# A change to a kernel

A Trainium2 kernel in raw Bass. Each change is traced through the code before it is run; then its result is given, and at the end why.

## The inputs

From the reference program:

~~~python
D_MODEL = 1024
BATCH = 1
SEQ = 256
DEPTH = 2
GRID_W = 64
HEAD_DIM = 64
NA_HEADS = (D_MODEL // 2) // HEAD_DIM
GQA_Q_HEADS = (D_MODEL // 2) // HEAD_DIM
GQA_KV_HEADS = GQA_Q_HEADS // 4
NA_KH_MAX = 8
NA_KW = 16
ROPE_THETA = 10000.0
Q_BLOCK = 128
NA_WIDTH = NA_HEADS * HEAD_DIM
GQA_WIDTH = GQA_Q_HEADS * HEAD_DIM
KV_WIDTH = GQA_KV_HEADS * HEAD_DIM
MIX_WIDTH = NA_WIDTH + GQA_WIDTH
IN_SPLITS = [NA_WIDTH, NA_WIDTH, NA_WIDTH, GQA_WIDTH, KV_WIDTH, KV_WIDTH]
IN_WIDTH = sum(IN_SPLITS)
IN_SPLIT_POINTS = [int(p) for p in np.cumsum(IN_SPLITS)[:-1]]
MEM_LEN = 256
MEM_HEADS = 4
MEM_HEAD_DIM = 128
MEM_WIDTH = MEM_HEADS * MEM_HEAD_DIM
D_FF = ((8 * D_MODEL // 3 + 127) // 128) * 128
CONV_W = 3
EPS = 1e-6
NEG_INF = -1e30
SSD_HEADS = 16
SSD_HEAD_DIM = 64
SSD_WIDTH = SSD_HEADS * SSD_HEAD_DIM
SSD_GROUPS = 4
SSD_STATE = 128
CONV_K = 4
SSD_CHUNK = 128
CONV_DIM = SSD_WIDTH + 2 * SSD_GROUPS * SSD_STATE
ATT_HEADS = 16
ATT_HEAD_DIM = 64
BAND_BLOCK = 128
def setup_inputs(seed=0):
    out = dict(first_inputs(seed))
    for name, value in second_inputs(seed + 1).items():
        if name != "x":
            out[name + "_2"] = value
    return out
def setup_inputs(seed=0):
    import zlib
    import numpy as np
    out = dict(_drawn_inputs(seed))
    spreads = {}
    factors = {'norm_mix': 4.271,
     'gqa_q_norm': 8.0,
     'gqa_k_norm': 8.0,
     'norm_mem_q': 8.0,
     'norm_mem_kv': 7.56,
     'ffn1_norm_2': 4.058,
     'd_skip_2': 37.256,
     'ssd_norm_2': 12.816,
     'q_norm_2': 22.08,
     'k_norm_2': 77.141,
     'ffn2_norm_2': 5.913,
     'conv_b_2': 3.253,
     'dt_bias_2': 2.711,
     'a_log_2': 3.3}
    for name, (base, spread) in spreads.items():
        noise = np.random.default_rng([zlib.crc32(name.encode()), seed]).standard_normal(out[name].shape)
        drawn = base * np.exp(spread * noise) if base else spread * noise
        out[name] = __import__('jax').numpy.asarray(drawn.astype(out[name].dtype))
    for name, factor in factors.items():
        out[name] = (out[name] * factor).astype(out[name].dtype)
    return out
~~~

## The kernel

This version passes the check below. Parts that the changes do not touch are left out, as marked.

~~~python
from contextlib import ExitStack
import numpy as np
import concourse.bass as bass
from concourse import mybir
F32 = mybir.dt.float32
FR = mybir.dt.float32r
I32 = mybir.dt.int32
ALU = mybir.AluOpType
ACT = mybir.ActivationFunctionType
AX = mybir.AxisListType
DEPTH = 2
S = 256
KD = 8
FF = 22
# ... lines 15 to 17 left out
AHEAD = 3
NEG = -1e30
C_ID, C_GAIN, C_COS, C_SIN, C_GR, C_KS, C_LC, C_CA, C_BL, C_ONE, C_HD = 0, 128, 160, 288, 416, 672, 800, 1184, 1568, 1570, 1572
C_N = 1588
P_MIX, P_MQ, P_MKV, P_FFN, P_CW, P_CB, P_QN, P_KN = 0, 8, 16, 24, 32, 164, 208, 209
# ... lines 23 to 37 left out
    def then_inc(self, sig, *keys):
        sig.n += sig.step
        for k in keys:
            sig.at[k] = sig.n
        if self.ins is not None:
            self.ins.then_inc(sig.sem, sig.step)
class Queue:
# ... lines 45 to 47 left out
    def wait_ge(self, sig, key=None):
        if self.eng is None:
            return
        v = sig.n if key is None else sig.at[key]
        if v > self.reached.get(sig.name, 0):
            self.reached[sig.name] = v
            self.eng.wait_ge(sig.sem, v)
    def dma(self, dst, src):
        return Issued(self.eng and self.eng.dma_start(dst, src))
    def mm(self, o, l, r, first, last, share=False):
        return Issued(self.eng and self.eng.matmul(o, l, r, start=first, stop=last, skip_group_check=share))
    def turn(self, o, i, ident):
        return Issued(self.eng and self.eng.transpose(o, i, ident))
    def act(self, f, o, i, scale=1.0, bias=0.0, acc=None):
        if self.eng is None:
            return Issued(None)
        if f is ACT.Copy:
            return Issued(self.eng.activation(o, i, f, scale=scale))
        if acc is None:
            return Issued(self.eng.activation(o, i, f, bias=bias, scale=scale))
        return Issued(self.eng.activation(o, i, f, bias=bias, scale=scale, accum_out=acc))
    def tt(self, o, a, b, op):
        return Issued(self.eng and self.eng.tensor_tensor(o, a, b, op))
    def ts(self, o, a, s1, s2, o0, o1=None):
        if self.eng is None:
            return Issued(None)
        if o1 is None:
            return Issued(self.eng.tensor_scalar(o, a, s1, None, o0))
        return Issued(self.eng.tensor_scalar(o, a, s1, s2, o0, o1))
    def stt(self, o, a, s, b, o0, o1):
        return Issued(self.eng and self.eng.scalar_tensor_tensor(out=o, in0=a, scalar=s, in1=b, op0=o0, op1=o1))
# ... lines 79 to 81 left out
        return Issued(self.eng and self.eng.tensor_reduce(o, i, AX.X, ALU.max, negate=True))
# ... lines 83 to 86 left out
    def fill(self, o, v):
        return Issued(self.eng and self.eng.memset(o, v))
# ... lines 89 to 97 left out
        for _ in self.gen:
            pass
def build(nc, x, mem, wts, wdt, bias, par, cst, gf, out):
    with ExitStack() as ctx:
        def sb(name, shape, dt=F32):
            return ctx.enter_context(nc.sbuf_tensor(name, shape, dt))
        X = sb("X", [128, 2, 1024])
# ... lines 105 to 107 left out
        GH, GL = GX[:, 0, :, :], GX[:, 1, :, :]
# ... lines 109 to 111 left out
        TMP = sb("TMP", [128, 5144])
        SQ = sb("SQ", [128, 4, 256])
        SS = sb("SS", [128, 16])
        M = sb("M", [128, 12288])
        CST = sb("CST", [128, C_N])
        PAR = sb("PAR", [128, P_N])
        RB = sb("RB", [128, S])
# ... lines 119 to 126 left out
        def signal(name, step=1):
            signals.append(Signal(name, step))
            return signals[-1]
# ... lines 130 to 135 left out
        tile, summed, spread, scored, turned, weighed, ssd = (
            signal(n) for n in ("tile", "summed", "spread", "scored", "turned", "weighed", "ssd"))
        hi, ahi, squared, aout, exped, ready = (
            signal(n) for n in ("hi", "ahi", "squared", "aout", "exped", "ready"))
        lo, alo, xnew, dout, small, added, made = (
            signal(n) for n in ("lo", "alo", "xnew", "dout", "small", "added", "made"))
        tabled, scaled = signal("tabled"), signal("scaled")
# ... lines 143 to 148 stand in the diff
        WT, SCB, TRB, OB, STB = (0, 1, 2), (3, 4), (5,), (6,), (7,)
        def cc(a, n):
            return CST[:, a:a + n]
        def col(a):
            return CST[:, C_GAIN + a:C_GAIN + a + 1] if a < P_CW else PAR[:, a:a + 1]
        def smc(a, n):
            return SM[:, a:a + n]
        ident = cc(C_ID, 128)
        def bank(key):
            return PS[BANK[key]]
        def halves_of(side):
            return HX if side == 0 else GX[:, :, 14:22, :]
        def H(side, k):
            h, _, o = SIDES[side]
            return h[:, o + k, :]
        def Lw(side, k):
            _, l, o = SIDES[side]
            return l[:, o + k, :]
# ... lines 167 to 202 left out
        def conv_t(i):
            return TMP[:, i % 8 * 520:i % 8 * 520 + 520]
# ... lines 205 to 211 left out
        def junk(i):
            return TMP[:, 3072 + i % 2 * 512:3584 + i % 2 * 512]
        def gate_t(t):
            return TMP[:, t * 512:t * 512 + 512]
# ... lines 216 to 226 stand in the diff
        MEM_RATES = [2, 2, 2, 1, 1, 0, 1, 1, 2]
        DIL_RATES = [1, 1, 1] + [1, 1, 0] * 3 + [0, 1, 0] * 5
        PREP_RATES = [0, 0, 0] + [0, 1, 0] + [1, 1, 0] + [0, 0, 0] + [1, 0, 0] * 5
# ... lines 230 to 245 left out
        RX, RX2, RM = smc(480, 2), smc(482, 2), smc(484, 2)
        R1, FG = smc(486, 4), smc(1004, 8)
        SCQ = SM[:, 540:560].rearrange("p (t n) -> p t n", t=2)
        SCN, SCM = smc(560, 2), smc(562, 2)
        SCL = SM[:, 580:644].rearrange("p (t n) -> p t n", t=2)
# ... lines 251 to 257 left out
        DT, EA, ADT = smc(852, 32), smc(884, 16), smc(900, 32)
# ... lines 259 to 288 left out
        def gqa_heads(L):
            hs = []
            for h in range(8):
                g, m = h % 2, h // 2
                p0 = 64 * g
                hs.append(dict(q=[GQ[p0:p0 + 64, m, t * 128:t * 128 + 128] for t in range(2)],
                               k=[GK[p0:p0 + 64, :]] * 2,
                               scale=[SCQ[:, t, 2 * m + g:2 * m + g + 1] for t in range(2)], bias=None,
# ... lines 297 to 300 left out
        def mem_heads(L):
            hs = []
            for h in range(4):
                hs.append(dict(q=[MQ[:, h, t * 128:t * 128 + 128] for t in range(2)], k=[MK[:, h, :]] * 2,
                               scale=[SCM[:, t:t + 1] for t in range(2)], bias=None,
# ... lines 306 to 309 left out
        def dil_heads(L):
            hs = []
            for h in range(16):
                p0, m = 64 * (h % 2), h // 2
                hs.append(dict(q=[Q2[p0:p0 + 64, m, t * 128:t * 128 + 128] for t in range(2)],
                               k=[K2[p0:p0 + 64, m, 0:128], K2[p0:p0 + 64, m, :]],
                               scale=[SCL[:, t, 2 * place(m) + h % 2:2 * place(m) + h % 2 + 1] for t in range(2)],
# ... lines 317 to 325 left out
        def pe_program(e):
            holds, order, at = {}, list(range(8)), [0]
            def take(key, allowed):
                b = next(x for x in order if x in allowed)
                order.remove(b)
                order.append(b)
                old = holds.get(b)
                for by in (aout, dout, alo, xnew, made, joined):
                    if old in by.at:
                        e.wait_ge(by, old)
                holds[b], BANK[key] = key, b
                return PS[b]
            def low_of(key):
                return glo if key[0] == "g" else alo
            def turn_x(st, c, by, allowed=WHOLE):
                for k in (4 * c, 4 * c + 2):
                    ps = take(("xt", st, k // 2), allowed)
                    for i in range(4):
                        t, f = i % 2, k + i // 2
                        e.wait_ge(*by(c, t))
# ... lines 346 to 359 stand in the diff
                    h, o = at[0] // 8, at[0] % 8 * 128
                    e.wait_ge(lo, h)
                    e.wait_ge(low_of(made_by), made_by)
                    wh, wl = WH[:, h % HS, o:o + ncol], WL[:, h % HS, o:o + ncol]
                    last = i == len(acts) - 1
                    at[0] += ncol // 128
                    for t in range(2):
                        e.mm(ps[t], t_cols(ah, t), wh, i == 0, False)
                        e.mm(ps[t], t_cols(ah, t), wl, False, False)
                        m = e.mm(ps[t], t_cols(al, t), wh, False, last)
                        done = [(key, t)] if last else []
                        if t == 1 and at[0] % 8 == 0:
                            done.append(("half", h))
                        if done:
# ... lines 374 to 386 stand in the diff
                            e.wait_ge(lo, "first" if at[0] < 4 else h)
                            e.wait_ge(low_of(made_by), made_by)
                            wh, wl = WH[:, h % HS, o:o + 128], WL[:, h % HS, o:o + 128]
                            e.mm(ps[n], wh, ah, i == 0, False)
                            e.mm(ps[n], wh, al, False, False)
                            m = e.mm(ps[n], wl, ah, False, i == 7)
                            at[0] += 1
                            done = [keys[n]] if i == 7 else []
                            if at[0] % 8 == 0:
                                done.append(("half", h))
                            if done:
                                m.then_inc(tile, *done)
                        HALF[keys[n]] = h
            def fm_tile(key, acts, allowed=WHOLE):
                ps = take(key, allowed)[:, 0:S]
                for i, (ah, al, made_by) in enumerate(acts):
                    h, o = at[0] // 8, at[0] % 8 * 128
                    e.wait_ge(lo, h)
                    e.wait_ge(low_of(made_by), made_by)
                    wh, wl = WH[:, h % HS, o:o + 128], WL[:, h % HS, o:o + 128]
                    last = i == len(acts) - 1
                    e.mm(ps, wh, ah, i == 0, False)
                    e.mm(ps, wh, al, False, False)
                    m = e.mm(ps, wl, ah, False, last)
                    at[0] += 1
                    done = [key] if last else []
                    if at[0] % 8 == 0:
                        done.append(("half", h))
                    if done:
                        m.then_inc(tile, *done)
                HALF[key] = h
# ... lines 418 to 425 left out
            def fm_halves(key, acts, xs, allowed=WHOLE):
                ps = take(key, allowed)
                for i, (ah, _, made_by) in enumerate(acts):
                    last = i == len(acts) - 1
# ... lines 430 to 436 left out
            def fm_four_halves(keys, acts, xs, st, by):
                ps = [take(k, WHOLE + STB) for k in keys]
                HALF[keys[0], 0] = at[0] // 8
                for part in range(2):
                    for n in range(4):
                        if part == 0 and n == 2:
                            turn_x(st, 1, by, WHOLE + STB)
                        for i in range(4 * part, 4 * part + 4):
                            ah, _, made_by = acts[i]
# ... lines 446 to 451 left out
                        HALF[keys[n]] = h
            def acts_of(st, side):
                return [(H(side, k), Lw(side, k), (st, k)) for k in range(KD)]
# ... lines 455 to 461 stand in the diff
                put_over(("rb", st), [RX[:, t:t + 1].to_broadcast([128, 128]) for t in range(2)], allowed)
            def residual(name, acts, st=None, allowed=WHOLE, late=None, first=None):
                for c in range(2):
                    for i, _ in enumerate(tm_wide((name, c), acts, 512, allowed if c or first is None else first)):
                        if c == 1 and st is not None and i == turn_at(len(acts)):
# ... lines 467 to 532 left out
            def block1(L):
                side = 1 if L else 0
                mix = acts_of(("mix", L), side)
# ... lines 536 to 593 left out
                def onward():
                    acts = [(GH[:, m, :], GL[:, m, :], (("na", L), m)) for m in range(4)]
                    yield from residual(("wo1", L), acts, allowed=WT + STB)
                    acts = [(GH[:, m, :], GL[:, m, :], (("gqa", L), m)) for m in range(4, 8)]
# ... lines 598 to 605 left out
                def values():
                    yield from tm_wide(("mv", L), mkv, 512, WT)
                    acts = [(GH[:, m, :], GL[:, m, :], (("mem", L), m)) for m in range(2)]
                    yield from residual(("mo1", L), acts, allowed=WT)
                fill = Steps(values())
                run(attention(("mem", L), mem_heads(L), [256, 256], fill, MEM_RATES, two=False))
                fill.rest()
                acts = [(GH[:, m, :], GL[:, m, :], (("mem", L), m)) for m in range(2, 4)]
# ... lines 614 to 628 stand in the diff
                acts, xs = acts_of((f, L), side), halves_of(side)
                fm_four_halves([(f, L, "t", n) for n in range(4)], acts, xs, (f, L), by)
                spread_at = 5 if f == "f1" and L == 0 else 4
                for n in range(4, 2 * FF):
# ... lines 633 to 635 left out
                acts = [(*G(side, m), (f, L, "g", m)) for m in range(FF)]
                run(residual((f, L, "down"), acts, st))
            def block2(L):
# ... lines 639 to 643 left out
                mix, whole = acts_of(("mix2", L), side), acts_of(("wmix2", L), 1 - side)
                def turn_qk(b, q, allowed):
# ... lines 646 to 648 left out
                    else:
                        e.wait_ge(aout, ("qk", L, b))
# ... lines 651 to 664 left out
                def dt_turn():
                    ps = take(("dtt", L), (6, 7))
                    e.wait_ge(aout, ("dt", L))
# ... lines 668 to 671 left out
                def dt_sums():
# ... lines 673 to 679 left out
                    for t in range(2):
                        for o in (0, 32):
                            m = e.mm(ps[o:o + 16, t * 128:t * 128 + 128], ADT[:, t * 16:t * 16 + 16], cc(C_CA, 128), True,
                                     True)
                    m.then_inc(ssd, ("cumt", L))
# ... lines 685 to 693 stand in the diff
                    fm_tile(("xbc", L, n), whole, (2, 3, 4, 5))
                    next(wide_steps)
                    if n == 1:
# ... lines 697 to 706 left out
                def others():
# ... lines 708 to 711 left out
                    acts = [(GH[:, m, :], GL[:, m, :], (("dil", L), m)) for m in range(8)]
# ... lines 713 to 796 left out
                acts = [(GH[:, 8 + m, :], GL[:, 8 + m, :], ("yk", L, m)) for m in range(8)]
                free = tuple(b for b in (0, 1, 2, 7) if b not in [BANK[(("wa", L), 1), t] for t in range(2)])
# ... lines 799 to 804 left out
        def act_program(e):
# ... lines 806 to 816 left out
            def high_x(st, k, gain, side):
                e.wait_ge(turned, ("xt", st, k // 2))
                e.act(ACT.Copy, H(side, k), bank(("xt", st, k // 2))[:, k % 2 * 256:k % 2 * 256 + 256],
                      scale=gain).then_inc(ahi, (st, k))
            def squares(st, c, by, gained=False):
# ... lines 822 to 825 left out
                for t in range(2):
                    e.wait_ge(*by(c, t))
                    e.wait_ge(squared)
                    e.act(ACT.Square, junk(t), X[:, t, c * 512:c * 512 + 512],
                          acc=SS[:, 2 * t + c:2 * t + c + 1]).then_inc(squared, (st, c, t))
                if gained and c == 0:
                    gained_squares(c)
            def gained_squares(c):
                for t in range(2):
                    e.wait_ge(made, ("gx", c, t))
                    e.wait_ge(squared)
                    e.act(ACT.Square, junk(t), gate_t(t), acc=SS[:, 4 + 2 * t + c:5 + 2 * t + c]).then_inc(
                        squared, ("gx", c, t))
            def residual(name, n, st=None, gain=None, side=0, gained=False, late=None):
                for c in range(2):
                    for i in range(n):
                        highs(((name, c), i))
                        if c == 1 and i == turn_at(n) and st is not None:
                            if n > 4:
                                squares(st, 0, lambda c, t: (xnew, (name, c, t)), gained)
                            for k in range(4):
                                high_x(st, k, gain(k), side)
                        if c == 1 and i == n - 1 and n <= 4 and st is not None:
                            squares(st, 0, lambda c, t: (xnew, (name, c, t)), gained)
                        if c == 0 and late is not None and i in late:
                            late[i]()
# ... lines 852 to 857 stand in the diff
                    high_x(st, k, gain(k), side)
            def run(gen):
                for _ in gen:
                    pass
            def out(dst, key, scale=1.0):
                highs(key)
                e.wait_ge(tile, key)
                e.act(ACT.Copy, dst, bank(key)[:, 0:S], scale=scale).then_inc(aout, key)
            def values_out(key, dst, c0, rx_by):
                e.wait_ge(small, rx_by)
                for t in range(2):
                    e.wait_ge(tile, (key, t))
                    i = e.act(ACT.Copy, dst[:, t, c0:c0 + 512], bank((key, t))[:, :], scale=RX[:, t:t + 1])
                    if t == 0:
                        i.then_inc(aout, (key, 0))
                    else:
                        i.then_inc(aout, (key, 1), key)
# ... lines 875 to 935 left out
            def block1(L):
                side = 1 if L else 0
                pb = L * P1
# ... lines 939 to 1058 left out
                def values():
# ... lines 1060 to 1064 left out
                    for t in range(2):
                        e.wait_ge(tile, (("mv", L), t))
                        i = e.act(ACT.Copy, MV[:, t, :], bank((("mv", L), t))[:, :])
                        if t == 0:
                            i.then_inc(aout, (("mv", L), 0))
                        else:
                            i.then_inc(aout, (("mv", L), 1), ("mv", L))
# ... lines 1072 to 1077 left out
                run(residual(("mo2", L), 2, ("ffn", L), lambda k: col(pb + P_FFN + k), 0))
                rest_of_x(("ffn", L), lambda k: col(pb + P_FFN + k), 0, ("up", L, 0))
                def identity(n):
                    ch = n % 2 * FF + n // 2
                    key = ("up", L, n)
# ... lines 1083 to 1089 stand in the diff
                    else:
                        e.wait_ge(tile, key)
                        e.act(ACT.Identity, conv_c(n), bank(key)[:, 0:S], scale=w, bias=col(pb + P_CB + ch)).then_inc(
                            ready, ("id", L, n))
                def gate(p):
                    e.wait_ge(made, ("c", L, 2 * p))
                    c = conv_c(2 * p)
                    e.act(ACT.Silu, c, c).then_inc(ready, ("silu", L, 2 * p))
                def high(p):
# ... lines 1099 to 1115 stand in the diff
                        identity(d)
                    for p in pair_at(n, 0, 1):
                        gate(p)
                if L + 1 < DEPTH:
                    run(residual(("down", L), FF, ("mix", L + 1), lambda k: col(pb + P1 + P_MIX + k), 1))
# ... lines 1121 to 1124 left out
            def swiglu(f, L, side, gain, then=(), final=False):
                def rest(n):
                    key = (f, L, "t", n)
                    e.wait_ge(tile, key)
                    if n >= 12:
                        e.wait_ge(alo, (f, L, "g", n // 2 - 6))
                    e.act(ACT.Copy, pair_t(n), bank(key)[:, S:2 * S]).then_inc(aout, key)
                def gate(p):
                    e.wait_ge(gscaled, (f, L, "gate", p))
                    e.act(ACT.Silu, pair_t(2 * p), pair_t(2 * p)).then_inc(ready, (f, L, "silu", p))
                def high(p):
                    e.wait_ge(made, (f, L, "h", p))
                    e.act(ACT.Copy, G(side, p)[0], pair_t(2 * p + 1)).then_inc(ahi, (f, L, "g", p))
# ... lines 1138 to 1154 left out
            def block2(L):
                side = 0 if L else 1
                pb = DEPTH * P1 + L * P2
                def gain1(k):
                    return FG[:, k:k + 1] if L == 0 else col(pb + Q_F1 + k)
                def gain2(k):
                    return col(pb + Q_MIX + k)
# ... lines 1162 to 1165 left out
                def raw_out(b):
                    for t in range(2):
# ... lines 1168 to 1173 left out
                        if t == 0:
                            i.then_inc(aout, key)
                        else:
                            i.then_inc(aout, key, ("qk", L, b))
                def features(b, q):
                    key = ("qkt", L, b, q)
                    e.wait_ge(turned, key)
                    m = (0, 0, 4, 4)[b] + 2 * q
                    dst = (K2 if b in (1, 2) else Q2)[:, m:m + 2, :].rearrange("p m s -> p (m s)")
                    e.act(ACT.Copy, dst, bank(key)[:, :], scale=col(pb + (Q_KN if b in (1, 2) else Q_QN))).then_inc(
                        aout, key)
                def band(m):
                    key = ("xbc", L, m)
                    e.wait_ge(tile, key)
                    e.act(ACT.Identity, band_t(m), bank(key)[:, 0:S], scale=col(pb + Q_CW + m + 48),
                          bias=col(pb + Q_CB + m)).then_inc(ready, ("band", L, m))
                def silu(m):
                    e.wait_ge(made, ("taps", L, m))
                    e.act(ACT.Silu, XC[:, m, :], band_t(m)).then_inc(ready, ("xc", L, m))
                def behind(n):
                    if 1 <= n <= 16:
                        band(n - 1)
                    if n >= 3:
# ... lines 1197 to 1209 stand in the diff
                    if n in (0, 8):
                        raw_out(1 + n // 8)
                    behind(n)
                    if n == 2:
                        e.wait_ge(ssd, ("dt", L))
                        e.act(ACT.Copy, SQ[0:16, 3, :], bank(("dt", L))[0:16, 0:S]).then_inc(aout, ("dt", L))
                    if n == 5:
                        e.wait_ge(small, ("ab", L))
                        e.act(ACT.Exp, U_, AB_, scale=-1.0).then_inc(ready, ("u", L))
                        e.act(ACT.Exp, EA, PAR[:, pb + Q_AL:pb + Q_AL + 16]).then_inc(ready, ("ea", L))
                    if n in (6, 7):
                        features(0, n - 6)
                    if n == 10:
# ... lines 1223 to 1225 left out
                        i.then_inc(ready, ("cumt", L))
# ... lines 1227 to 1229 left out
                def z_tanh(m):
                    key = ("z", L, m)
                    if m >= 6:
                        e.wait_ge(dout, ("z", L, m - 6))
# ... lines 1234 to 1311 left out
        def dve_program(e):
            def lows(key):
                lows_to(min(HALF[key] + AHEAD, 2 * UNITS - 1))
            def lows_to(n):
                while e.half <= n:
                    h = e.half
                    e.wait_ge(hi, h)
                    e.tt(WL[:, h % HS, :], RAW[:, h % RAWS, :],
                         WH[:, h % HS, :].bitcast(F32), ALU.subtract).then_inc(lo, h)
                    e.half += 1
            def low_x(st, k, gain, side):
                e.wait_ge(ahi, (st, k | 1))
                i = e.stt(Lw(side, k), bank(("xt", st, k // 2))[:, k % 2 * 256:k % 2 * 256 + 256], gain,
                          H(side, k).bitcast(F32), ALU.mult, ALU.subtract)
                if k % 2 == 0:
# ... lines 1327 to 1332 stand in the diff
                e.ts(t.bitcast(I32), v.bitcast(I32), 1, None, ALU.arith_shift_right).then_inc(small)
                e.wait_ge(small)
                e.ts(y.bitcast(I32), t.bitcast(I32), -1.0, 1597463007.0, ALU.mult, ALU.add).then_inc(small)
                for _ in range(3):
# ... lines 1337 to 1339 left out
                    e.stt(t, t, -0.5, v, ALU.mult, ALU.mult).then_inc(small)
                    e.wait_ge(small)
                    e.stt(y, t, 1.5, y, ALU.add, ALU.mult).then_inc(small)
                e.wait_ge(small)
                return y
            def mean_square(o):
# ... lines 1346 to 1348 left out
                e.ts(smc(0, 2), smc(0, 2), 1.0 / 1024, EPS, ALU.mult, ALU.add).then_inc(small)
            def norm(st):
                e.wait_ge(squared, (st, 1, 1))
                mean_square(0)
                y = newton(2)
                e.stt(RX2, y, 1.0 / 64, y, ALU.mult, ALU.mult).then_inc(small)
                e.copy(RX, y).then_inc(small, ("rx", st))
# ... lines 1356 to 1374 left out
            def rms_over(st):
                e.wait_ge(spread, ("rb", st))
                e.copy(RB[:, :], bank(("rb", st))[:, 0:S]).then_inc(dout, ("rb", st))
            def gained_x(c):
# ... lines 1379 to 1381 left out
                for t in range(2):
                    if c == 1:
                        e.wait_ge(squared, ("gx", 0, t))
                    e.tt(gate_t(t), X[:, t, c * 512:c * 512 + 512], GF[:, c * 512:c * 512 + 512], ALU.mult).then_inc(
                        made, ("gx", c, t))
            def final_norm(st):
                e.wait_ge(squared, ("gx", 1, 1))
# ... lines 1389 to 1393 left out
                e.stt(smc(2, 2), smc(2, 2), 1.0 / 1024, R1[:, 2:4], ALU.mult, ALU.mult).then_inc(small)
                e.wait_ge(small)
                e.ts(smc(2, 2), smc(2, 2), EPS, None, ALU.add).then_inc(small)
                y = newton(4)
                e.copy(R1[:, 0:2], y[:, 0:2]).then_inc(small, "r1")
                e.tt(RX, y[:, 0:2], y[:, 2:4], ALU.mult).then_inc(small, ("rx", st))
            def settle(c, t):
# ... lines 1401 to 1412 stand in the diff
                        key = ((name, c), t)
                        xs = X[:, t, c * 512:c * 512 + 512]
                        e.wait_ge(tile, key)
                        e.wait_ge(xnew)
                        if scaled:
                            e.stt(xs, bank(key)[:, :], 0.5, xs, ALU.mult, ALU.add).then_inc(xnew, (name, c, t), key)
# ... lines 1419 to 1499 left out
            def block1(L):
                side = 1 if L else 0
                pb = L * P1
                def gain(k):
# ... lines 1504 to 1540 left out
                def rotate(out, tmp, src, cos, sin, heads, key):
# ... lines 1542 to 1546 left out
                    for h in range(2):
                        by = sin.rearrange("p (a r f) -> p a r f", a=2, r=2)[:, :, h, :]
# ... lines 1549 to 1648 left out
                def gain_f(k):
                    return col(pb + P_FFN + k)
                run(residual(("mo2", L), 2, ("ffn", L), gain_f, 0))
                lows_to(HALF[("up", L, 0), 0] + AHEAD)
# ... lines 1653 to 1667 stand in the diff
                        e.stt(c, u[:, 2:258], col(w + 88), c, ALU.mult, ALU.add).then_inc(made, ("c", L, n))
                    else:
                        ps = bank(key)
                        e.stt(c[:, 1:S], ps[:, 0:S - 1], col(w), c[:, 1:S], ALU.mult, ALU.add).then_inc(made)
                        e.wait_ge(made)
                        e.stt(c[:, 0:S - 1], ps[:, 1:S], col(w + 88), c[:, 0:S - 1], ALU.mult, ALU.add).then_inc(
                            made, ("c", L, n), key)
                def product(p):
                    c = conv_t(2 * p + 1)[:, 260:516]
                    e.wait_ge(ready, ("silu", L, 2 * p))
                    e.wait_ge(made, ("c", L, 2 * p + 1))
                    e.tt(c, conv_t(2 * p)[:, 260:516], c, ALU.mult).then_inc(made, ("gv", L, p))
                def scaled_tile(n):
                    key = ("up", L, n)
                    e.wait_ge(tile, key)
                    e.tt(conv_t(n)[:, 1:257], bank(key)[:, 0:S], RB[:, :], ALU.mult).then_inc(dout, key)
                e.wait_ge(edged, L)
                for n in range(2 * FF + 5):
                    if n < 2 * FF:
                        lows(("up", L, n))
# ... lines 1688 to 1698 stand in the diff
                        product(p)
                if L + 1 < DEPTH:
                    run(residual(("down", L), FF, ("mix", L + 1), lambda k: col(pb + P1 + P_MIX + k), 1))
                else:
                    run(residual(("down", L), FF, ("f1", 0), lambda k: FG[:, k:k + 1], 1, gained=True))
            def swiglu(f, L, side, gain, then=(), final=False):
                def join(n):
                    key, u = (f, L, "t", n), pair_t(n)
                    e.wait_ge(aout, key)
                    e.tt(u, u, bank(key)[:, 0:S], ALU.add).then_inc(joined, key)
# ... lines 1709 to 1712 left out
                def low(p):
                    gh, gl = G(side, p)
                    e.wait_ge(ahi, (f, L, "g", p))
                    e.tt(gl, pair_t(2 * p + 1), gh.bitcast(F32), ALU.subtract).then_inc(alo, (f, L, "g", p))
# ... lines 1717 to 1743 left out
            def block2(L):
                side = 0 if L else 1
                pb = DEPTH * P1 + L * P2
                def gain1(k):
                    return FG[:, k:k + 1] if L == 0 else col(pb + Q_F1 + k)
                def gain2(k):
                    return col(pb + Q_MIX + k)
                swiglu("f1", L, side, gain1, (("mix2", L), gain2, side), L == 0)
                lows_to(HALF[("qk", L, 0), 0] + AHEAD)
                for k in range(4, 8):
# ... lines 1754 to 1760 stand in the diff
                e.tt(WDL[:, :], WD[:, :], WDH[:, :].bitcast(F32), ALU.subtract).then_inc(made, ("wdl", L))
                def dt_in_tokens():
                    e.wait_ge(ssd, ("dtt", L))
# ... lines 1764 to 1768 left out
                    m.then_inc(dout, ("dtt", L))
                    e.wait_ge(dout)
                    e.stt(AB_, X_, -1.0, X_, ALU.mult, ALU.max).then_inc(small, ("ab", L))
                def dt_ratio():
                    e.wait_ge(ready, ("u", L))
                    e.ts(Z_, U_, 2.0, None, ALU.add).then_inc(small)
# ... lines 1775 to 1781 left out
                    e.ts(P_, Z2_, 1.0 / 17, None, ALU.mult).then_inc(small)
# ... lines 1783 to 1797 left out
                def dt_sums():
                    e.wait_ge(ssd, ("cum", L))
                    st = bank(("cum", L))
                    e.ts(NA_, st[:, 0:32], -1.0, None, ALU.mult).then_inc(small)
                    e.wait_ge(small)
                    e.tt(L0, st[:, 32:48], NA_[:, 0:16], ALU.add).then_inc(dout, ("cum", L))
                def taps(m):
                    key, c, w = ("xbc", L, m), band_t(m), pb + Q_CW + m
                    e.wait_ge(ready, ("band", L, m))
# ... lines 1807 to 1816 left out
                def sums(b):
                    for t in range(2):
                        e.wait_ge(squared, ("qk", L, b, t))
                        e.total(SUMS[:, t, 8 * b:8 * b + 8], sq_wide(t).rearrange("p (h d) -> p h d", h=8)).then_inc(
# ... lines 1821 to 1833 stand in the diff
                    lows(("xbc", L, n))
                    lows((("qk", L, 2 + n // 8), n % 8))
                    behind(n)
# ... lines 1837 to 1848 left out
                    if n == 11:
                        dt_sums()
                        e.wait_ge(ready, ("cumt", L))
                        e.tt(CUM[32:48, :], bank(("cumt", L))[32:48, 0:256], CUM[32:48, :].bitcast(F32),
                             ALU.subtract).then_inc(dout, ("cumt", L))
# ... lines 1854 to 1871 left out
                def prepared():
                    for b in range(4):
# ... lines 1874 to 1876 left out
                        for t in range(2):
                            dst = XD[:, t, b * 256:b * 256 + 256].rearrange("p (h d) -> p h d", h=4)
                            by = DT[:, t * 16 + 4 * b:t * 16 + 4 * b + 4].unsqueeze(2).to_broadcast([128, 4, 64])
# ... lines 1880 to 1989 left out
            def last_scales(L):
# ... lines 1991 to 1996 left out
                for t in range(2):
                    e.ts(SCL[:, t, 24:32], y3[:, t, :], RX[:, t:t + 1], 0.125, ALU.mult, ALU.mult).then_inc(
                        small, ("scl", L, 1))
            e.fill(SS[:, 12:13], 0.0).then_inc(made, "begun")
            e.fill(SQ[:, 0, :], 0.0).then_inc(made, "zeros")
# ... lines 2002 to 2009 left out
        def pool_program(e):
            def tables(L):
# ... lines 2012 to 2014 left out
                for b, (c, sn) in enumerate(((QC, QS), (KC, KS))):
                    g = cc(C_GR + 128 * L + 64 * b, 64)
                    e.tt(c, cos, g.unsqueeze(1).to_broadcast([128, 2, 64]), ALU.mult)
                    for h in range(2):
# ... lines 2019 to 2024 stand in the diff
                    e.wait_ge(small, (a, "den", j))
                    for t in range(2):
                        sl = keys_of(widths, t)
                        m = e.ts(exp_t(a, j)[:, sl], exp_t(a, j)[:, sl], den[:, t:t + 1], 1.0, ALU.mult, ALU.mult)
                    m.then_inc(scaled, (a, "p", j))
            for L in range(DEPTH):
# ... lines 2031 to 2036 left out
                divide(("gqa", L), 8, [256, 256])
                divide(("mem", L), 4, [256, 256])
                e.wait_ge(weighed, (("mem", L), 1))
# ... lines 2040 to 2045 stand in the diff
                    e.tt(gl, conv_t(2 * p + 1)[:, 260:516], gh.bitcast(F32), ALU.subtract).then_inc(glo, ("g", L, p))
            def swiglu(f, L):
                e.wait_ge(dout, ("rb", (f, L)))
                for p in range(FF + 1):
                    if p < FF:
                        a = pair_t(2 * p)
                        e.wait_ge(joined, (f, L, "t", 2 * p))
                        e.tt(a, a, RB[:, :], ALU.mult).then_inc(gscaled, (f, L, "gate", p))
                    if p >= 1:
                        a = pair_t(2 * p - 2)
                        e.wait_ge(ready, (f, L, "silu", p - 1))
# ... lines 2057 to 2062 stand in the diff
                    for q in range(2):
                        for t in range(2):
                            k = raw_t(b, t)[:, q * 256:q * 256 + 256].rearrange("p (h d) -> p h d", h=4)
                            o = 8 * b + 4 * q
                            by = SCL[:, t, o:o + 4].unsqueeze(2).to_broadcast([128, 4, 64])
# ... lines 2068 to 2070 left out
                for m in range(8):
                    y = XC[:, m, :]
                    e.wait_ge(dout, ("z", L, m))
                    e.wait_ge(dout, ("y", L, m))
                    e.tt(y, y, Z[:, m, :], ALU.mult).then_inc(gated, ("yz", L, m))
                swiglu("f2", L)
        def sp_program(e):
# ... lines 2078 to 2081 left out
            e.dma(X[:, :, 0:512], x[:, :, 0:512]).then_inc(x_in[0], 0)
# ... lines 2083 to 2123 left out
        def _(e):
            sp_program(Queue(e))
        @block.scalar
        def _(e):
            act_program(Queue(e))
        @block.vector
        def _(e):
            dve_program(Queue(e))
        @block.tensor
        def _(e):
            pe_program(Queue(e))
        @block.gpsimd
        def _(e):
# ... lines 2137 to 2148 left out
def weights(d):
    hs = []
    for l in range(DEPTH):
# ... lines 2152 to 2161 left out
        up = d["w_up"][l].reshape(1024, 2, FF, 128).transpose(0, 2, 1, 3).reshape(1024, -1)
# ... lines 2163 to 2262 left out
~~~

## The check

Each version is built for the chip and then run in the instruction-level simulator with its race detector on. The run must end, and the outputs must be finite and agree with the reference within bounds. A version can fail by a data race, a semaphore race, a deadlock, NaN or inf, wrong values, a read of memory that it has not written, or a refusal by the build. The simulator fills memory that was never written with NaN and refuses most reads of bytes that still belong to an earlier tile.

## Change 1, to the kernel above

~~~diff
--- before.py
+++ after.py
@@ -143,6 +143,7 @@
         joined, gscaled = signal("joined"), signal("gscaled")
         edged, glo = signal("edged"), signal("glo")
         gated = signal("gated")
+        widened = signal("widened")
         BANK, HALF = {}, {}
         SIDES = [(HH, HL, 0), (GH, GL, 14)]
         WHOLE = tuple(range(7))
@@ -216,11 +217,10 @@
         def pair_t(n):
             o = (1024, 1536, 2048, 2560, 4096, 4608)[n // 2 % 6] + n % 2 * 256
             return TMP[:, o:o + 256]
-        def even_t(st, c, t):
-            if st[0] == "wffn" and c == 1:
-                return SQ.rearrange("p k s -> p (k s)")[:, t * 512:t * 512 + 512]
-            o = (3120 if st[0] == "wffn" else 2048) + t * 512
-            return TMP[:, o:o + 512]
+        def xs_t(k):
+            return M[:, 6144 + k * 256:6400 + k * 256]
+        def xs_pair(q):
+            return M[:, 6144 + q * 512:6656 + q * 512]
         NA_RATES = [3, 3, 3] + [1, 1, 0] * 3 + [1, 1, 1]
         NA_PARTS = [3, 3, 3] + [1, 1, 1] + [1, 2, 1] * 2 + [1, 1, 1]
         GQA_RATES = [1, 1, 0] * 5
@@ -346,14 +346,6 @@
                         src = X[:, t, f * 128:f * 128 + 128]
                         m = e.turn(ps[:, i * 128:i * 128 + 128], src, ident)
                     m.then_inc(turned, ("xt", st, k // 2))
-            def turn_even(st, c, allowed=WHOLE):
-                for k in (4 * c, 4 * c + 2):
-                    ps = take(("xt", st, k // 2), allowed)
-                    for i in range(4):
-                        t, f = i % 2, k % 4 + i // 2
-                        e.wait_ge(ready if st[0] == "wffn" else made, (st, c, t))
-                        m = e.turn(ps[:, i * 128:i * 128 + 128], even_t(st, c, t)[:, f * 128:f * 128 + 128], ident)
-                    m.then_inc(turned, ("xt", st, k // 2))
             def tm_wide(key, acts, ncol, allowed=WHOLE):
                 ps = [take((key, t), allowed)[:, 0:ncol] for t in range(2)]
                 for i, (ah, al, made_by) in enumerate(acts):
@@ -374,13 +366,15 @@
                             m.then_inc(tile, *done)
                     HALF[key] = HALF[key, i] = h
                     yield
-            def fm_four(keys, acts, st, by, allowed=WHOLE):
+            def fm_four(keys, acts, st, by, allowed=WHOLE, over=None):
                 ps = [take(k, allowed)[:, 0:S] for k in keys]
                 HALF[keys[0], 0] = at[0] // 8
                 for part in range(2):
                     for n in range(4):
                         if part == 0 and n == (3 if st and st[0] in ("mq", "ffn") else 2) and st is not None:
                             turn_x(st, 1, by)
+                        if part == 1 and n == 3 and over is not None:
+                            rms_over(st, over)
                         for i in range(4 * part, 4 * part + 4):
                             ah, al, made_by = acts[i]
                             h, o = at[0] // 8, at[0] % 8 * 128
@@ -455,7 +449,7 @@
             def put_over(key, cols, allowed=WHOLE):
                 ps = take(key, allowed)
                 for t in range(2):
-                    m = e.mm(ps[:, t * 128:t * 128 + 128], cols[t], ident, True, True)
+                    m = e.turn(ps[:, t * 128:t * 128 + 128], cols[t], ident)
                 m.then_inc(spread, key)
             def rms_over(st, allowed=WHOLE):
                 e.wait_ge(small, ("rx", st))
@@ -614,15 +608,9 @@
                 run(residual(("mo2", L), acts, ("ffn", L), WHOLE + STB))
                 ffn, whole = acts_of(("ffn", L), 0), acts_of(("wffn", L), 1)
                 fm_four([("up", L, n) for n in range(4)], ffn, ("ffn", L), lambda c, t: (xnew, (("mo2", L), c, t)),
-                        WHOLE + STB)
-                free = tuple(b for b in WHOLE + STB if b not in [BANK["up", L, n] for n in range(4)])
-                turn_even(("wffn", L), 0, free)
-                rms_over(("ffn", L), free)
-                fm_tile(("up", L, 4), ffn, free)
-                turn_even(("wffn", L), 1, (BANK["rb", ("ffn", L)], BANK["up", L, 0]))
-                fm_tile(("up", L, 5), ffn, (BANK["up", L, 1],))
-                for n in range(6, 2 * FF):
-                    fm_tile(("up", L, n), whole)
+                        WHOLE + STB, WHOLE + STB)
+                for n in range(4, 2 * FF):
+                    fm_tile(("up", L, n), ffn if n < 8 else whole, WHOLE + STB)
                 acts = [(*G(1, m), ("g", L, m)) for m in range(FF)]
                 run(residual(("down", L), acts, ("mix", 1) if L == 0 else ("f1", 0)))
             def swiglu(f, L, side, by, st=None):
@@ -685,9 +673,10 @@
                 for i, _ in enumerate(tm_wide(("qk", L, 0), mix, 512, (0, 1, 2, 3, 4, 5))):
                     if i == 1:
                         turn_x(("mix2", L), 1, lambda c, t: (xnew, (("f1", L, "down"), c, t)), WHOLE + STB)
-                for i, _ in enumerate(tm_wide(("qk", L, 1), mix, 512, (6, 7))):
-                    if i in (1, 4):
-                        turn_even(("wmix2", L), i // 4, (0, 1, 2, 3, 4, 5))
+                    if i == 5:
+                        rms_over(("mix2", L), (0, 1, 2, 3, 4, 5))
+                for _ in tm_wide(("qk", L, 1), mix, 512, (6, 7)):
+                    pass
                 wide_steps = (s for b, banks in ((2, (0, 1)), (3, (6, 7)))
                               for s in tm_wide(("qk", L, b), mix, 512, banks))
                 for n in range(16):
@@ -852,6 +841,12 @@
                         yield
                 if st is not None:
                     squares(st, 1, lambda c, t: (xnew, (name, c, t)), gained)
+            def copies_x(st):
+                for q in range(4):
+                    e.act(ACT.Copy, xs_pair(q), bank(("xt", st, q))[:, :]).then_inc(aout, ("xt", st, q))
+            def high_whole(st, k, gain, side):
+                e.wait_ge(widened, (st, k // 2))
+                e.act(ACT.Copy, H(side, k), xs_t(k), scale=gain).then_inc(ahi, (st, k))
             def rest_of_x(st, gain, side, key):
                 highs_to(HALF[key, 0] + AHEAD)
                 for k in range(4, 8):
@@ -1083,7 +1078,7 @@
                     w = col(pb + P_CW + 44 + ch)
                     if n >= 8:
                         e.wait_ge(glo, ("g", L, (n - 8) // 2))
-                    if n < 6:
+                    if n < 8:
                         e.wait_ge(dout, key)
                         e.act(ACT.Identity, conv_c(n), conv_t(n)[:, 1:257], scale=w, bias=col(pb + P_CB + ch)).then_inc(
                             ready, ("id", L, n))
@@ -1099,17 +1094,13 @@
                     e.wait_ge(made, ("gv", L, p))
                     e.act(ACT.Copy, G(1, p)[0], conv_c(2 * p + 1)).then_inc(ahi, ("g", L, p))
                 highs(("up", L, 0))
-                e.wait_ge(small, ("rx", ("ffn", L)))
-                for c in range(2):
-                    for t in range(2):
-                        e.act(ACT.Copy, even_t(("wffn", L), c, t), X[:, t, c * 512:c * 512 + 512],
-                              scale=RX[:, t:t + 1]).then_inc(ready, (("wffn", L), c, t))
+                copies_x(("ffn", L))
                 for n in range(2 * FF + 5):
                     if n < 2 * FF:
                         highs(("up", L, n))
-                    if n in (1, 3):
-                        for k in range(2 * n - 2, 2 * n + 2):
-                            high_x(("wffn", L), k, col(pb + P_FFN + k), 1)
+                    if n in (5, 7):
+                        for k in range(2 * n - 10, 2 * n - 6):
+                            high_whole(("wffn", L), k, col(pb + P_FFN + k), 1)
                     for p in pair_at(n, 1, 2):
                         high(p)
                     for d in taps_at(n + 1):
@@ -1197,13 +1188,15 @@
                         silu(n - 3)
                 for i in range(KD):
                     highs((("qk", L, 0), i))
+                    if i == 2:
+                        copies_x(("mix2", L))
                 for i in range(KD):
                     highs((("qk", L, 1), i))
                     if i == 1:
                         raw_out(0)
-                    if i in (2, 5):
-                        for k in range(4 * (i // 3), 4 * (i // 3) + 4):
-                            high_x(("wmix2", L), k, gain2(k), 1 - side)
+                    if i in (5, 7):
+                        for k in range(2 * i - 10, 2 * i - 6):
+                            high_whole(("wmix2", L), k, gain2(k), 1 - side)
                 for n in range(16):
                     highs(("xbc", L, n))
                     highs((("qk", L, 2 + n // 8), n % 8))
@@ -1327,6 +1320,9 @@
                     i.then_inc(alo, (st, k))
                 else:
                     i.then_inc(alo, (st, k), ("xt", st, k // 2))
+            def low_whole(st, k, gain, side):
+                e.wait_ge(ahi, (st, k))
+                e.stt(Lw(side, k), xs_t(k), gain, H(side, k).bitcast(F32), ALU.mult, ALU.subtract).then_inc(alo, (st, k))
             def newton(n):
                 v, y, t = smc(0, n), smc(160, n), smc(320, n)
                 e.wait_ge(small)
@@ -1401,12 +1397,6 @@
                 xs = X[:, t, c * 512:c * 512 + 512]
                 e.stt(xs, xs, R1[:, t:t + 1], GF[:, c * 512:c * 512 + 512], ALU.mult, ALU.mult).then_inc(
                     xnew, ("settle", c, t))
-            def even(st, c):
-                if c == 1:
-                    e.wait_ge(turned, ("xt", st, 1))
-                for t in range(2):
-                    e.ts(even_t(st, c, t), X[:, t, c * 512:c * 512 + 512], RX[:, t:t + 1], None, ALU.mult).then_inc(
-                        made, (st, c, t))
             def residual(name, n, st=None, gain=None, side=0, gained=False, scaled=False, late=None, behind=False):
                 def update(c):
                     for t in range(2):
@@ -1653,15 +1643,16 @@
                 for k in range(4, 8):
                     low_x(("ffn", L), k, gain_f(k), 0)
                 norm(("ffn", L))
+                lows_to(HALF["up", L, 0] + AHEAD - 1)
+                rms_over(("ffn", L))
                 lows(("up", L, 0))
-                rms_over(("ffn", L))
                 e.wait_ge(dout)
                 def taps(n):
                     ch = n % 2 * FF + n // 2
                     key = ("up", L, n)
                     c, w = conv_t(n)[:, 260:516], pb + P_CW + ch
                     e.wait_ge(ready, ("id", L, n))
-                    if n < 6:
+                    if n < 8:
                         u = conv_t(n)
                         e.stt(c, u[:, 0:256], col(w), c, ALU.mult, ALU.add).then_inc(made)
                         e.wait_ge(made)
@@ -1688,11 +1679,13 @@
                     if n in (0, 2):
                         scaled_tile(n)
                         scaled_tile(n + 1)
-                    if n in (5, 6):
+                    if n in (5, 7):
+                        for k in range(2 * n - 10, 2 * n - 6):
+                            low_whole(("wffn", L), k, gain_f(k), 1)
+                    if 5 <= n <= 8:
                         scaled_tile(n - 1)
-                    if n in (1, 3):
-                        for k in range(2 * n - 2, 2 * n + 2):
-                            low_x(("wffn", L), k, gain_f(k), 1)
+                    if n == 8:
+                        e.wait_ge(edged, ("last", L))
                     for d in taps_at(n):
                         taps(d)
                     for p in pair_at(n, 1, 1):
@@ -1754,7 +1747,6 @@
                     low_x(("mix2", L), k, gain2(k), side)
                 norm(("mix2", L))
                 e.wait_ge(small)
-                even(("wmix2", L), 0)
                 if L == 0:
                     e.copy(HEAD[:, :], CST[:, C_HD:C_HD + 16]).then_inc(made, "head")
                 e.wait_ge(ready, ("wdh", L))
@@ -1821,13 +1813,13 @@
                             added, ("qk", L, b, t))
                 for i in range(KD):
                     lows((("qk", L, 0), i))
+                    if i == 5:
+                        rms_over(("mix2", L))
                 for i in range(KD):
                     lows((("qk", L, 1), i))
-                    if i == 2:
-                        even(("wmix2", L), 1)
-                    if i in (3, 6):
-                        for k in range(4 * (i // 6), 4 * (i // 6) + 4):
-                            low_x(("wmix2", L), k, gain2(k), 1 - side)
+                    if i in (5, 7):
+                        for k in range(2 * i - 10, 2 * i - 6):
+                            low_whole(("wmix2", L), k, gain2(k), 1 - side)
                     if i == 7:
                         sums(0)
                 for n in range(16):
@@ -2019,6 +2011,12 @@
                         gh = g.rearrange("p (a r f) -> p a r f", a=2, r=2)[:, :, 1 - h, :]
                         m = e.tt(halves(sn, h), halves(sin, h), gh.unsqueeze(1).to_broadcast([128, 2, 2, 16]), ALU.mult)
                 m.then_inc(tabled, L)
+            def widen(st, by):
+                e.wait_ge(dout, ("rb", st))
+                for q in range(4):
+                    e.wait_ge(aout, ("xt", st, q))
+                    x = xs_pair(q).rearrange("p (k s) -> p k s", k=2)
+                    e.tt(x, x, RB[:, :].unsqueeze(1).to_broadcast([128, 2, S]), ALU.mult).then_inc(widened, (by, q))
             def divide(a, n, widths):
                 for j in range(n):
                     den = smc(522 + 4 * (j % 4), 2)
@@ -2040,6 +2038,11 @@
                 for n in range(6):
                     m = e.fill(conv_t(n)[:, 0:258:257], 0.0)
                 m.then_inc(edged, L)
+                e.wait_ge(squared, (("ffn", L), 1, 1))
+                for n in range(6, 8):
+                    m = e.fill(conv_t(n)[:, 0:258:257], 0.0)
+                m.then_inc(edged, ("last", L))
+                widen(("ffn", L), ("wffn", L))
                 for p in range(FF):
                     gh, gl = G(1, p)
                     e.wait_ge(ahi, ("g", L, p))
@@ -2057,6 +2060,7 @@
                         e.tt(a, a, RB[:, :], ALU.mult).then_inc(gscaled, (f, L, "silu", p - 1))
             for L in range(DEPTH):
                 swiglu("f1", L)
+                widen(("mix2", L), ("wmix2", L))
                 e.wait_ge(small, ("scl", L, 0))
                 for b in (1, 2):
                     e.wait_ge(aout, ("qk", L, b))
~~~

### Trace

1. The hunks, in order.
- New signal `widened`.
- `even_t` gives way to `xs_t(k)` = M[6144+256k : 6400+256k] and `xs_pair(q)` = M[6144+512q : 6656+512q].
- PE: `turn_even` removed; `fm_four` gains `over`; `put_over` uses `turn`; "up" tiles 4..43 on `WHOLE + STB`, `whole` from n = 8; in block2 `rms_over(("mix2", L))` at i = 5 of ("qk", L, 0).
- ACT: new `copies_x` (PSUM "xt" banks to M, `aout`) and `high_whole`; `identity` limit 6 to 8; `copies_x` called for "ffn" and "mix2".
- DVE: new `low_whole`; `even` removed; `rms_over` moved ahead of `lows(("up", L, 0))`; `taps` limit 8; `scaled_tile` covers 4..7; wait on `edged` "last"; `rms_over(("mix2", L))` added.
- Pool: new `widen`; edge fill for `conv_t(6)`, `conv_t(7)`.

2. Who frees an "xt" bank? `take` runs `for by in (aout, dout, alo, xnew, made, joined): if old in by.at: e.wait_ge(by, old)`. Until now `low_x` released it with `i.then_inc(alo, (st, k), ("xt", st, k // 2))`. `copies_x` adds `then_inc(aout, ("xt", st, q))`, so the new holder waits for both readers, provided the key is in `aout.at`. The passing code uses the same lookup for keys set in `act_program`, and the new key is set there too. The consequence is that the PE cannot retake "xt" bank q until ACT has run copy q.

3. Does ACT read an "xt" bank beside DVE? `copies_x` has no wait: `e.act(ACT.Copy, xs_pair(q), bank(("xt", st, q))[:, :])`. Against the PE it is covered, since `high_x` earlier on the same queue waited `turned` for all four. Against DVE, `low_x` reads the same bank after `e.wait_ge(ahi, (st, k | 1))`, a wait built so that DVE reads only once ACT has finished both halves. The new copy comes after `high_x(7)`, which is what starts `low_x(6)` and `low_x(7)` on bank q = 3. The only instructions between are `highs(("up", L, 0))`, whose body is left out. By the printed `lows` pattern it reaches `HALF["up", L, 0] + AHEAD`. The Trainium skill, "PSUM — Partial Sum Buffer", states that a ScalarE read and a VectorE read of one bank and quadrant collide. The question stays open until the timing of `highs` is known, which step 4 supplies.

4. Half counts in the ffn `fm_four`. Let h0 = `HALF[keys[0], 0]`. Each (part, n) uses 4 steps of `at`, 8 per half: part 0 n = 0,1 is h0; n = 2,3 is h0+1; part 1 n = 0,1 is h0+2; n = 2,3 is h0+3. So HALF["up", L, 0] = h0+2. `rest_of_x` fills highs to h0+3; `highs(("up", L, 0))` goes on to h0+5. Half h0+4 or h0+5 reuses a slot `h % HS`, and HS is left out. With a slot wait on ("half", h) for h ≥ h0+2, the PE had already waited `alo` for k = 7, which would close step 3. With HS ≥ 4 the wait for h0+5 is on h0+1 or earlier, which says nothing of `low_x(4..7)`. The new DVE line `lows_to(HALF["up", L, 0] + AHEAD - 1)` asks for h0+4 before `rms_over`, while the PE's `rms_over` at part 1, n = 3, apart from the `take` of its bank, only waits `small`; no cycle forms there.

5. Bank count in the ffn `fm_four`: eight banks. `residual(("mo2", L), ...)` holds wide tiles and xt 0, xt 1. `fm_four` takes four for up 0..3, `turn_x(st, 1, by)` two from WHOLE for xt 2, xt 3. Live at part 1: up 0..3 and xt 0..3, all eight, if xt 0 and xt 1 were not retaken earlier. Order of takes: (mo2,0)×2, (mo2,1)×2, xt 0, xt 1, filling six; up 0, up 1 take the two oldest others; up 2, up 3 take the (mo2,0) banks; xt 2, xt 3 take the oldest in WHOLE, the (mo2,1) banks unless one is bank 7, in which case xt 3 takes xt 0's bank. That case would have the PE wait copy 0 at part 0, n = 3, before half h0+1 ends; the starting order is in left-out lines.

6. The "rb" take at part 1, n = 3 picks the oldest, xt 0's bank, and waits `aout` ("xt", st, 0). ACT reaches `copies_x` only after highs to h0+5. At that point the PE has finished h0+2 and stands inside h0+3. A cycle needs the high of h0+5 to wait on half h0+3, which means HS ≤ 2; with `AHEAD = 3` highs run three halves ahead, so HS is at least 4. The cycle does not form. The same bound removes the slot wait hoped for in step 4: h0+5 waits at most on ("half", h0+1), which the PE signals with acts 0..3 and `turn_x(st, 1)` only.

7. Another route to order copy 2 and 3 behind `low_x(4..7)`: the high of h0+5 might wait `lo` for an older half, since DVE reads WH. DVE ran `lows_to(h0 + 3)` before `low_x(4..7)` and h0+4 after them. A wait from the high of h0+5 falls on h0+5−HS ≤ h0+1, before those reads. Nothing printed orders ACT's read of the xt 2 and xt 3 banks after `alo` (st, 5) and (st, 7). The conflict of step 3 stands.

8. Block2. `copies_x(("mix2", L))` follows `highs` at i = 2. Each `tm_wide` step with ncol 512 moves `at` by 4, so i = 2 is half h0+1, highs to h0+4, slot wait at most h0, acts 0 and 1. DVE's `low_x(("mix2", L), k)` for k = 4..7 is again unordered with copies 2 and 3.

9. The M region 6144..8192 lies inside 12288 columns. What else lives there is left out. `widen` waits `dout` "rb" and `aout` q; `high_whole` waits `widened`; `low_whole` waits `ahi`. Removing `turn_even` and `even` drops only waits on their own buffers. `H(1, k)` is GX rows 14..21, written at the same stage as before.

10. Edges: `conv_t(6)` is TMP 3120..3640, `conv_t(7)` 3640..4160, over `junk` 3072..4096. The fill waits `squared` (("ffn", L), 1, 1); `scaled_tile(6)` waits `tile`, after the PE's `small` wait, which follows `squared`. `taps` reads after `edged` "last" if `taps_at` gives 6 no earlier than n = 8; that function is left out. Tiles 4..7 are all scaled for n = 5..8. RB is rewritten for "mix2" after the f1 down projection, behind Pool's f1 uses. The transpose of a broadcast column gives the same rows as the matmul, fp32 in and out; the Trainium skill does not say whether a step-0 transpose input is refused.

11. Weighing. The deadlock of step 6 is excluded by the ring depth, and that of step 5 depends on an unseen order. The unwaited PSUM read in `copies_x` has no printed line closing it and first occurs in block1, L = 0. The forecast is a PSUM bank conflict between `copies_x` and `low_x`.

Verdict before the run: it fails with a data race (chance of passing: 30 in 100).

### Result

The version failed with a data race.

~~~text
PsumBankConflict: PSUM bank conflict (core 0): Activation READ(PS0) and the earlier DVE READ(PS0) both use PSUM bank 0, partitions 0-31, and nothing orders them: the earlier instruction is DVE instruction #267 and engine Activation is only synchronized with DVE instructions through #264.
Prior Instruction I-5798 : DVE TensorScalarPtr out=[dt.float32r@HX_set+3328:[[4096, 128], [1, 256]]] in=[dt.float32@PS0_set+256:[[512, 128], [1, 256]], dt.float32@CST_set+157:[[1588, 128], [1, 1]], dt.float32@HX_set+1280:[[4096, 128], [1, 256]]] op0=AluOpType.mult reverse0=False op1=AluOpType.subtract reverse1=False apply_transpose=False is_tensor_scalar_addr=False is_scalar_tensor_tensor=True is_tensor_tensor_scan=False negate_second_output=False  update:S[s_alo]++1
Current Instruction I-1696 : ACT Activation out=[dt.float32@M_set+7168:[[12288, 128], [1, 512]]] in=[dt.float32@PS0_set:[[512, 128], [1, 512]], 0, 1, 0] func=ActivationFunctionType.Copy  update:S[s_aout]++1
~~~

## Trying a fix

Steps 3 and 7 found it. M offset 7168 is `xs_pair(2)`, so ACT's instruction is copy 2 of `copies_x`; HX offset 1280 makes DVE #267 `low_x` for k = 5. ACT knows DVE only through #264. Each copy needs `alo` for its bank, in block2 too.

~~~diff
--- before.py
+++ after.py
@@ -844,4 +844,5 @@
             def copies_x(st):
                 for q in range(4):
+                    e.wait_ge(alo, ("xt", st, q))
                     e.act(ACT.Copy, xs_pair(q), bank(("xt", st, q))[:, :]).then_inc(aout, ("xt", st, q))
             def high_whole(st, k, gain, side):
~~~

The odd `low_x` records `("xt", st, q)` in `alo`, after both DVE reads, so each copy follows them for "ffn" and "mix2" alike. DVE runs `low_x` up to k = 7 before `rms_over`, needing only earlier `high_x` and halves, so no cycle is seen. Still unproved are the reuse of M 6144 to 8192 and the left-out `taps_at`; either could hide a second race. Passing is likelier than not. Chance of passing: 70 in 100.

The patched version passed the check.

The run confirms the missing order: with one wait in `copies_x` the check passes, and neither the doubted reuse of M nor `taps_at` brought a second race; the patched version was not run on a chip. The patch cures the fault and keeps every part of the change. It gives up the overlap of copies 2 and 3 with DVE's reads of the same bank, which was the fault itself. The "mix2" call, through the same function, was not tested alone.

## Why change 1 failed

The Trainium skill, "PSUM — Partial Sum Buffer", gives the rule: two engines on one bank and quadrant at once collide, reads against reads included. Reads that overlap on a chip end in an error status, and colliding readers mostly get wrong data. Before the change, the `ahi` wait in `low_x` sufficed, because ACT did not read the bank after `high_x`.

The trace in hindsight. The forecast was right, by the real cause: steps 3 and 7 decided it. Steps 4, 6, 7 and 8 also leaned on the left-out `highs` and on HS ≥ 4 inferred from `AHEAD = 3`; the message confirms the missing order, not the value of HS. Step 5 left the starting bank order open; the message shows only that xt 2 lay in bank 0. The pass of the patched version settles, in the simulator, the deadlock doubts of steps 5 and 6, the M region of step 9, and the edges and the broadcast transpose of step 10. Step 8's second conflict was never reported by a run, since the failing one stopped earlier; the added wait covers it in the patched version. Step 9 is wrong that `H(1, k)` is written at the same stage as before: for "wffn" the diff moves those writes on ACT from `if n in (1, 3):` to `if n in (5, 7):`. The check found no fault from that move.

To carry over. When a change adds a ScalarE or VectorE access to a PSUM bank and quadrant that the other engine also reads or writes, find the wait or chain of waits that orders it against each of that engine's accesses there, in one direction or the other. Two waits on the PE instruction that filled the bank do not order the two readers between themselves.
